# A change to a kernel

A Trainium2 kernel in Tile. Each change is traced through the code before it is run; then its result is given, and at the end why.

## The inputs

From the reference program:

~~~python
D_MODEL = 1024
BATCH = 1
SEQ = 512
DEPTH = 2
GRID_W = 64
CTX_LEN = 256
N_EVEN = (DEPTH + 1) // 2
N_ODD = DEPTH // 2
N_MOD = 6
D_FF = 4 * D_MODEL
HEAD_DIM = D_MODEL // 16
MLA_HEADS = 8
MLA_NOPE = HEAD_DIM
MLA_ROPE = HEAD_DIM // 2
MLA_V = HEAD_DIM
MLA_Q_LORA = 3 * D_MODEL // 8
MLA_KV_LORA = D_MODEL // 4
GQA_HEADS = 8
GQA_KV_HEADS = 2
GQA_DIM = HEAD_DIM
ATTN_PARTS = (MLA_Q_LORA, MLA_KV_LORA, MLA_ROPE,
              GQA_HEADS * GQA_DIM, GQA_KV_HEADS * GQA_DIM, GQA_KV_HEADS * GQA_DIM)
ATTN_IN = sum(ATTN_PARTS)
ATTN_SPLITS = tuple(sum(ATTN_PARTS[:i + 1]) for i in range(len(ATTN_PARTS) - 1))
MIX_WIDTH = MLA_HEADS * MLA_V + GQA_HEADS * GQA_DIM
ROPE_THETA = 10000.0
Q_BLOCK = 128
HYENA_ORDER = 2
HYENA_SHORT = 3
HYENA_BANDS = 8
HYENA_EMB = 1 + 2 * HYENA_BANDS
HYENA_FILTER_HIDDEN = 64
HYENA_FAST_DECAY = 0.3
HYENA_SLOW_DECAY = 1.5
HYENA_TARGET = 1e-2
EPS = 1e-6
kernel_name = "hybrid_mla_gqa_hyena_dit"
F32 = jnp.float32
~~~

The reference program's inputs, by name, type and shape:

~~~text
x: float32 [1, 512, 1024]
c: float32 [1, 1024]
ctx: float32 [1, 256, 1024]
c_ctx: float32 [1024]
w_mod: float32 [2, 1024, 6144]
b_mod: float32 [2, 6144]
norm1_g: float32 [2, 1024]
norm2_g: float32 [2, 1024]
mlp_w1: float32 [2, 1024, 4096]
mlp_w2: float32 [2, 4096, 1024]
a_w_in: float32 [1, 1024, 1440]
a_q_a_g: float32 [1, 384]
a_w_q_b: float32 [1, 384, 768]
a_kv_a_g: float32 [1, 256]
a_w_kv_b: float32 [1, 256, 1024]
a_q_norm_g: float32 [1, 64]
a_k_norm_g: float32 [1, 64]
a_w_out: float32 [1, 1024, 1024]
h_w_in: float32 [1, 1024, 3072]
h_conv_w: float32 [1, 3, 3072]
h_conv_b: float32 [1, 3072]
h_f_w1: float32 [1, 17, 64]
h_f_b1: float32 [1, 64]
h_f_w2: float32 [1, 64, 64]
h_f_b2: float32 [1, 64]
h_f_w3: float32 [1, 64, 64]
h_f_b3: float32 [1, 64]
h_f_freq: float32 [1, 3, 64]
h_f_w4: float32 [1, 64, 4096]
h_skip: float32 [1, 2, 1024]
h_w_out: float32 [1, 1024, 1024]
final_g: float32 [1024]
~~~

## The kernel

This version passes the check below. Parts that the changes do not touch are left out, as marked.

~~~python
import math
from itertools import chain
from contextlib import ExitStack
import numpy as np
import concourse.bass as bass
import concourse.tile as tile
from concourse import mybir
F32 = mybir.dt.float32
F32R = mybir.dt.float32r
AF = mybir.ActivationFunctionType
ALU = mybir.AluOpType
AX = mybir.AxisListType
P = 128
D, S, C, FF = 1024, 512, 256, 4096
L = S + C
KD = D // P
EPS = 1e-6
QL, KVL, RP, HD = 384, 256, 32, 64
NH = 8
SC_MLA = 1.0 / math.sqrt(96.0)
SC_GQA = 1.0 / math.sqrt(64.0)
MAGIC = 12582912.0
TWO_PI_HI = 6.28125
TWO_PI_LO = 2.0 * math.pi - TWO_PI_HI
HALVES = (slice(0, 256), slice(256, 512))
class Split:
    def __init__(self, hi, lo):
        self.hi, self.lo = hi, lo
    def __getitem__(self, key):
        return Split(self.hi[key], self.lo[key])
class Alias:
    def __init__(self, pool, names):
        self.pool, self.names = pool, names
    def tile(self, shape, dtype, name):
        slot, bufs = self.names[name]
        return self.pool.tile(shape, dtype, name=slot, bufs=bufs)
def f(ap):
    return ap.bitcast(F32)
class Kernel:
    def __init__(self, tc, a, out, dbg=None):
        self.tc, self.nc, self.a, self.out, self.dbg = tc, tc.nc, a, out, dbg or {}
        self.bg = []
    def dump(self, name, ap):
        if name in self.dbg:
            self.nc.sync.dma_start(out=self.dbg[name], in_=ap)
    def rows(self, ap):
        return ap[0].rearrange("(b p o) d -> o b p d", b=2, o=2)
    def tick(self, n=1):
        for _ in range(n):
            while self.bg:
                try:
                    next(self.bg[0])
                    break
                except StopIteration:
                    self.bg.pop(0)
    def zip_bg(self, *lists):
        qs = [list(q) for q in lists]
        while any(qs):
            for q in qs:
                while q:
                    try:
                        next(q[0])
                        break
                    except StopIteration:
                        q.pop(0)
            yield
    def drain(self):
        while self.bg:
            self.tick()
    def mm3(self, ps, w, x, first, last):
        mm = self.nc.tensor.matmul
        mm(ps, w.hi, x.hi, start=first, stop=False)
        mm(ps, w.hi, x.lo, start=False, stop=False)
        mm(ps, w.lo, x.hi, start=False, stop=last)
    def big(self):
        return self.psA.tile([P, 2, 512], F32, name="big")
    def sm(self):
        return self.psB.tile([P, 512], F32, name="sm")
    def split_w(self, r3, wp=None):
        nc = self.nc
        wp = wp or self.wp
        kt, n = r3.shape[1], r3.shape[2]
        hi = wp.tile([P, kt, n], F32R, name="whi")
        lo = wp.tile([P, kt, n], F32R, name="wlo")
        nc.scalar.copy(hi, r3)
        nc.vector.tensor_tensor(out=lo, in0=r3, in1=f(hi), op=ALU.subtract)
        return Split(hi, lo)
    def fetch(self, src, kt, n):
        raw = self.wp.tile([P, kt, n], F32, name="wraw")
        self.nc.sync.dma_start(out=raw, in_=src.rearrange("(k p) n -> p k n", p=P))
        return raw
    def weights(self, srcs, kt):
        raw = self.fetch(srcs[0], kt, srcs[0].shape[1])
        for i, src in enumerate(srcs):
            cur, n = raw, src.shape[1]
            if i + 1 < len(srcs):
                raw = self.fetch(srcs[i + 1], kt, srcs[i + 1].shape[1])
            yield [self.split_w(cur[:, :, m:min(m + P, n)]) for m in range(0, n, P)]
    def weight(self, src, kt, n, wps=(None, None)):
        raw = self.fetch(src, kt, n)
        return [self.split_w(raw[:, :, m:min(m + P, n)], wps[m // P]) for m in range(0, n, P)]
    def weight_heads(self, src, kt, heads, e0, en, per):
        raw = self.wp.tile([P, kt, heads, en], F32, name="wraw")
        v = src.rearrange("(k p) (h e) -> p k h e", p=P, e=per)
        for k in range(kt):
            self.nc.sync.dma_start(out=raw[:, k], in_=v[:, k, :, e0:e0 + en])
        return self.split_w(raw.rearrange("p k h e -> p k (h e)"))
    def split_to(self, dst, src, act=True, lo_eng=None):
        nc = self.nc
        if act:
            nc.scalar.copy(dst.hi, src)
        else:
            nc.vector.tensor_copy(dst.hi, src)
        (lo_eng or nc.vector).tensor_tensor(out=dst.lo, in0=src, in1=f(dst.hi), op=ALU.subtract)
    def newton(self, y, v, t, eng=None):
        V = self.nc.vector
        (eng or V).tensor_tensor(out=t, in0=y, in1=y, op=ALU.mult)
        V.scalar_tensor_tensor(out=t, in0=t, scalar=-0.5, in1=v, op0=ALU.mult, op1=ALU.mult)
        V.scalar_tensor_tensor(out=y, in0=t, scalar=1.5, in1=y, op0=ALU.add, op1=ALU.mult)
    def rsqrt_bcast(self, pool, ps, n, inv_n, tag, tmp=None):
        nc = self.nc
        y = pool.tile([P, n], F32, name=tag + "y")
        v = pool.tile([P, n], F32, name=tag + "v")
        t = pool.tile([P, n], F32, name=tmp or tag + "t")
        nc.scalar.activation(out=y, in_=ps, func=AF.Abs_reciprocal_sqrt, bias=self.epsc, scale=inv_n)
        nc.vector.tensor_scalar(out=v, in0=ps, scalar1=inv_n, scalar2=EPS, op0=ALU.mult, op1=ALU.add)
        self.newton(y, v, t)
        return y
    def constants(self):
        nc, a = self.nc, self.a
        cp = self.const
        cst = cp.tile([P, a["k_cst"].shape[1]], F32, name="cst")
# ... lines 133 to 135 left out
        self.ind = cst[:, 256:256 + 63].rearrange("p (j m) -> p j m", m=9)
        self.modL = [cst[:, 416 - 32 * b:544 - 32 * b] for b in range(4)]
        self.ones = cp.tile([P, P], F32, name="ones")
        nc.vector.memset(self.ones, 1.0)
        self.epsc = cp.tile([P, 1], F32, name="epsc")
        nc.vector.memset(self.epsc, EPS)
        self.epsc2 = cp.tile([P, 1], F32, name="epsc2")
    def conditioning(self, tp):
        nc, a = self.nc, self.a
        rows = lambda ap: ap.rearrange("(n p) -> n p", p=P)
        r = tp.tile([16, P], F32, name="crow")
# ... lines 147 to 149 left out
        ps = self.sm()
        nc.tensor.transpose(ps[:, 0:16], r, self.ident[0:16, 0:16])
        cc = self.const.tile([P, 16], F32, name="silu")
        nc.vector.tensor_copy(cc, ps[:, 0:16])
        self.silu = cc[:, 0:8]
        self.silu2 = lambda k: cc[:, k:k + 9:8]
    def vectors(self, tp):
# ... lines 157 to 159 left out
        A = tp.tile([P, P], F32, name="vA")
        B = tp.tile([P, P], F32, name="vB")
        Cv = tp.tile([32, P], F32, name="vC")
# ... lines 163 to 181 left out
        self.Acol = cp.tile([P, P], F32, name="Acol")
        self.Bcol = cp.tile([P, P], F32, name="Bcol")
        self.Ccol = cp.tile([P, 8], F32, name="Ccol")
        ps = self.big()[:, 0]
        nc.tensor.transpose(ps[:, 128:237], B[0:109], self.ident[0:109, 0:109])
        nc.vector.tensor_copy(self.Bcol[:, 0:109], ps[:, 128:237])
        nc.tensor.transpose(ps[:, 0:128], A, self.ident)
        nc.tensor.transpose(ps[:, 256:264], Cv[0:8], self.ident[0:8, 0:8])
        nc.vector.tensor_copy(self.Acol, ps[:, 0:128])
        nc.vector.tensor_copy(self.Ccol, ps[:, 256:264])
        B_ = self.Bcol
# ... lines 193 to 200 left out
    def mod_start(self, tp):
        nc, a = self.nc, self.a
        ps = [self.sm() for _ in range(4)]
        self.xnT = tp.tile([P, KD, L], F32, name="xnT")
        xs = []
        for k in range(KD):
            w = tp.tile([P, 2048], F32, name="wm", bufs=3)
            nc.sync.dma_start(out=w, in_=a["w_mod"][0, k * P:(k + 1) * P, 0:2048])
            if 1 <= k < 7:
                xt = tp.tile([P, D], F32, name="n0x", bufs=3)
                t = k - 1
                src = self.rows(a["x"])[t // 2, t % 2] if t < 4 else a["ctx"][0, (t - 4) * P:(t - 3) * P]
                nc.sync.dma_start(out=xt, in_=src)
                xs.append(xt)
            for n in range(4):
                nc.tensor.matmul(ps[n][0:2], self.silu2(k), w[:, 512 * n:512 * n + 512],
                                 start=(k == 0), stop=(k == KD - 1))
            if k >= 2:
                self.norm0(tp, k - 2, xs[k - 2])
        self.mod_ps = ps
    def norm0(self, tp, t, xt):
        nc = self.nc
        xn = tp.tile([P, D], F32, name="n0n", bufs=2)
        st = tp.tile([P, 4], F32, name="n0s", bufs=2)
# ... lines 225 to 230 left out
        for src, dst in ((xt, self.xT), (xn, self.xnT)):
# ... lines 232 to 234 left out
            for k in range(KD):
                nc.tensor.transpose(ps[:, k], src[:, k * P:(k + 1) * P], self.ident)
            o = dst[:, :, t * P:(t + 1) * P]
            if src is xt:
                nc.scalar.copy(o, ps)
            else:
                nc.vector.tensor_copy(o, ps)
    def mod_finish(self, tp):
        nc, ps, cp = self.nc, self.mod_ps, self.const
        rows = []
        for n in range(4):
            row = tp.tile([2, 512], F32, name=f"modrow{n}")
            if n % 2:
                nc.vector.tensor_copy(row, ps[n][0:2])
            else:
                nc.scalar.copy(row, ps[n][0:2])
            rows.append(row)
        pt = self.big()[:, 0]
        for m in range(16):
            nc.tensor.transpose(pt[:, 2 * m:2 * m + 2], rows[m // 4][:, 128 * (m % 4):128 * (m % 4) + 128],
                                self.ident[0:2, 0:2])
        ptv = pt[:, 0:32].rearrange("p (m v) -> p v m", v=2)
        self.shsc = []
        for v in range(2):
            t = cp.tile([P, 16], F32, name=f"shsc{v}")
# ... lines 260 to 263 left out
    def modulate0(self, h, v, cols):
        nc = self.nc
        for k in range(KD):
            sh, g = self.shsc[v][:, k:k + 1], self.shsc[v][:, 8 + k:9 + k]
            x = self.xnT[:, k, cols]
            nc.vector.tensor_scalar(out=x, in0=x, scalar1=g, scalar2=sh, op0=ALU.mult, op1=ALU.add)
            self.split_to(h[:, k], x)
    def mod_chunks(self, l, ms, res):
        nc, a = self.nc, self.a
        nm = len(ms)
        out = self.const.tile([P, nm, 8], F32, name=f"mod{l}_{ms[0]}")
        for i, m in enumerate(ms):
            res[m] = out[:, i]
        def gen():
            mb = self.mod_bufs
            R = self.const.tile([P, 4, 32], F32, name="modR", bufs=1)
            for i, m in enumerate(ms):
                acc = self.modp.tile([P, 1024], F32, name="modacc", bufs=1)
                for k in range(KD):
                    w = self.modp.tile([P, 1024], F32, name="modw", bufs=mb)
                    nc.sync.dma_start(out=w, in_=a["w_mod"][l, k * P:(k + 1) * P, m * D:(m + 1) * D])
                    s = self.silu[:, k:k + 1]
                    if m == 2 and l == 0:
                        nc.scalar.activation(out=w if k else acc, in_=w, func=AF.Identity, scale=s)
                        if k:
                            nc.gpsimd.tensor_tensor(out=acc, in0=acc, in1=w, op=ALU.add)
                    elif k == 0:
                        nc.vector.tensor_scalar(out=acc, in0=w, scalar1=s, scalar2=None, op0=ALU.mult)
                    else:
                        nc.vector.scalar_tensor_tensor(out=acc, in0=w, scalar=s, in1=acc, op0=ALU.mult, op1=ALU.add)
                    yield
                tr = self.modp.tile([P, 1024], F32, name="modw", bufs=mb)
                nc.vector.transpose(tr, acc)
                nc.vector.tensor_reduce(out=R[:, i], in_=tr.rearrange("p (b i) -> p b i", i=32),
                                        axis=AX.X, op=ALU.add)
                yield
            ps = self.sm()
            Rv = R.rearrange("p m (k b) -> p m k b", b=4)
            o = ps[:, 0:nm * 8].rearrange("p (m k) -> p m k", k=8)
            for b in range(4):
                nc.tensor.matmul(o, self.modL[b], Rv[:, 0:nm, :, b], start=(b == 0), stop=(b == 3))
            for i, m in enumerate(ms):
                nc.vector.tensor_tensor(out=out[:, i], in0=o[:, i], in1=self.bmod(l, m), op=ALU.add)
                if m in (1, 4):
                    self.fold_gain(out[:, i], self.n1g(l) if m == 1 else self.n2g(l))
            yield
        return gen()
    def fold_gain(self, sc, g):
        self.nc.vector.scalar_tensor_tensor(out=sc, in0=sc, scalar=1.0, in1=g, op0=ALU.add, op1=ALU.mult)
    def inv_rms(self, np_, cols):
# ... lines 314 to 316 left out
        acc = np_.tile([P, n], F32, name="nacc")
        for k in range(KD):
            s = acc if k == 0 else np_.tile([P, n], F32, name="nsq")
            nc.scalar.activation(out=s, in_=self.xT[:, k, cols], func=AF.Square)
            if 0 < k < KD - 1:
                nc.gpsimd.tensor_tensor(out=acc, in0=acc, in1=s, op=ALU.add)
        nc.tensor.matmul(ps, self.ones, acc, start=True, stop=False)
        nc.tensor.matmul(ps, self.ones, s, start=False, stop=True)
        return self.rsqrt_bcast(np_, ps, n, 1.0 / D, "n")
    def normT(self, np_, h, gcol, shcol, cols):
        nc = self.nc
        R = self.inv_rms(np_, cols)
        yield
        n = cols.stop - cols.start
        for k in range(KD):
            t = np_.tile([P, n], F32, name="nxr")
            u = np_.tile([P, n], F32, name="nu")
# ... lines 334 to 336 left out
            if k % 2:
                nc.scalar.activation(out=u, in_=t, func=AF.Identity, bias=shcol[:, k:k + 1])
            else:
                nc.vector.tensor_scalar(out=u, in0=t, scalar1=shcol[:, k:k + 1], scalar2=None, op0=ALU.add)
            (nc.gpsimd if k % 2 else nc.vector).tensor_tensor(out=h.lo[:, k, cols], in0=u, in1=f(h.hi[:, k, cols]), op=ALU.subtract)
    def new_h(self, hp):
        return Split(hp.tile([P, KD, S], F32R, name="h_hi"), hp.tile([P, KD, S], F32R, name="h_lo"))
    def rope(self, pool, out, src, cos, sin, mask, tag):
        nc = self.nc
        sh = pool.tile(list(src.shape), F32, name=tag + "sh")
        nc.vector.stream_shuffle(sh, src, mask)
        nc.gpsimd.tensor_tensor(out=out, in0=src, in1=cos, op=ALU.mult)
        nc.vector.tensor_tensor(out=sh, in0=sh, in1=sin, op=ALU.mult)
        nc.gpsimd.tensor_tensor(out=out, in0=sh, in1=out, op=ALU.add)
    def row_scale(self, ip, tp, ps, n, scale):
        nc = self.nc
        row = tp.tile([8, S], F32, name="srow")[0:n]
        nc.scalar.copy(row, ps[0:n])
        pt = self.sm()[:, 0:4 * n]
        for t in range(4):
            nc.tensor.transpose(pt[:, n * t:n * t + n], row[:, t * P:(t + 1) * P], self.ident[0:n, 0:n])
        y = ip.tile([P, 4 * n], F32, name=f"qry{n}")
        v, t_ = (tp.tile([P, 32], F32, name=nm)[:, 0:4 * n] for nm in ("qrv", "qrt"))
        nc.scalar.activation(out=y, in_=pt, func=AF.Abs_reciprocal_sqrt, bias=self.epsc)
        nc.vector.tensor_scalar(out=v, in0=pt, scalar1=EPS, scalar2=None, op0=ALU.add)
        self.newton(y, v, t_)
        nc.vector.tensor_scalar(out=y, in0=y, scalar1=scale, scalar2=None, op0=ALU.mult)
        return y.rearrange("p (t j) -> p t j", j=n)
    def attn_in(self, hl, hc, w0, gp, ip, tp):
        nc, a = self.nc, self.a
        w_in = a["a_w_in"][0]
        rt = tp.tile([P, 2, S], F32, name="ropet")
# ... lines 369 to 373 left out
        def flush(n=0):
            while len(later) > n:
                later.pop(0)()
        def block_done(fn=None, n=1):
            if fn:
                later.append(fn)
            flush(n)
            next(hidden, None)
            self.tick(3)
        def proj(ps, w, mn=P):
            for k in range(KD):
                self.mm3(ps[0:mn, 0, :], w[:, k], hl[:, k], k == 0, k == KD - 1)
            for k in range(KD):
                self.mm3(ps[0:mn, 1, 0:C], w[:, k], hc[:, k], k == 0, k == KD - 1)
        flat = lambda ps: ps.rearrange("p b n -> p (b n)")[:, 0:L]
        ws = self.weights([w_in[:, i:j] for i, j in ((928, 1184), (1184, 1440), (0, 256), (256, 384), (384, 640), (640, 672))], KD)
        pss = self.sm()
        self.gq = []
        for c in range(2):
            w = w0 if c == 0 else next(ws)
            if c == 0:
                p2 = [self.sm(), self.sm()]
                for k in range(KD):
                    for m in range(2):
                        self.mm3(p2[m], w[m][:, k], hl[:, k], k == 0, k == KD - 1)
            for m in range(2):
                j = 2 * c + m
                ps = p2[m] if c == 0 else self.sm()
                for k in range(KD):
                    if c:
                        self.mm3(ps, w[m][:, k], hl[:, k], k == 0, k == KD - 1)
                s = tp.tile([P, S], F32, name="sqS", bufs=2)
                nc.scalar.activation(out=s, in_=ps, func=AF.Square)
                q0 = tp.tile([P, S], F32, name="gq0")
                nc.scalar.activation(out=q0, in_=ps, func=AF.Identity, scale=self.Ccol[:, 6:7])
                block_done(lambda j=j, s=s: nc.tensor.matmul(pss[0:8], self.ind[:, j, 0:8], s, start=(j == 0), stop=(j == 3)), 2 if c == 0 else 1)
                q = gp.tile([P, S], F32, name=f"gq{j}")
                self.rope(tp, q, q0, rt[:, 0], rt[:, 1], m16, "rp")
                self.gq.append(q)
        w = next(ws)
        psk = self.big()
        proj(psk, w[0])
        gk = tp.tile([P, L], F32, name="prj", bufs=3)
        nc.scalar.copy(gk, flat(psk))
        sq = tp.tile([P, L], F32, name="sqL")
        nc.scalar.activation(out=sq, in_=gk, func=AF.Square)
        block_done()
        flush()
        self.qscale = [self.row_scale(ip, tp, pss, 8, SC_GQA)]
        psv = self.big()
        proj(psv, w[1])
        gvT = tp.tile([P, L], F32, name="prj", bufs=3)
        nc.scalar.copy(gvT, flat(psv))
        block_done()
        pr = self.big()
        for b, n in ((0, S), (1, C)):
            nc.tensor.matmul(pr[:, b, 0:n], self.bones, sq[:, b * S:b * S + n], start=True, stop=True)
        R = self.rsqrt_bcast(tp, flat(pr), L, 1.0 / HD, "r", "sqL")
        nc.vector.scalar_tensor_tensor(out=gk, in0=gk, scalar=self.Ccol[:, 7:8], in1=R,
# ... lines 433 to 436 left out
        for g in range(2):
            st = Split(gp.tile([P, L], F32R, name=f"gK{g}hi"), gp.tile([P, L], F32R, name=f"gK{g}lo"))
            o, x = slice(64 * g, 64 * g + 64), slice(64 - 64 * g, 128 - 64 * g)
            nc.scalar.copy(st.hi[o], gk[o])
            nc.vector.tensor_tensor(out=st.lo[o], in0=gk[o], in1=f(st.hi[o]), op=ALU.subtract)
            nc.scalar.copy(st.hi[x], f(st.hi[o]))
            nc.scalar.copy(st.lo[x], f(st.lo[o]))
            self.gK.append(st)
        self.gV = ip.tile([P, 6, 2, P], F32R, name="gV")
        def values():
            pv = self.big()
            pvf = pv.rearrange("p b n -> p (b n)")
            for t in range(6):
                nc.tensor.transpose(pvf[:, t * P:(t + 1) * P], gvT[:, t * P:(t + 1) * P], self.ident)
            pv4 = pvf[:, 0:L].rearrange("p (t g e) -> p t g e", t=6, g=2)
            nc.scalar.copy(self.gV[:, :, :, 0:64], pv4)
            nc.vector.tensor_tensor(out=self.gV[:, :, :, 64:128], in0=pv4, in1=f(self.gV[:, :, :, 0:64]),
                                    op=ALU.subtract)
        later.append(values)
        psc = self.sm()
        self.cq = Split(ip.tile([P, 3, S], F32R, name="cqhi"), ip.tile([P, 3, S], F32R, name="cqlo"))
        for c, n in ((0, 256), (1, 128)):
            w = next(ws)
            for mm in range(n // P):
# ... lines 461 to 464 left out
                s = tp.tile([P, S], F32, name="sqS", bufs=2)
                nc.scalar.activation(out=s, in_=ps, func=AF.Square)
                block_done(lambda m=m, s=s: nc.tensor.matmul(psc[0:1], self.ind[:, 4 + m, 8:9], s, start=(m == 0), stop=(m == 2)))
                q0 = tp.tile([P, S], F32, name="gq0")
                nc.scalar.activation(out=q0, in_=ps, func=AF.Identity, scale=self.qag(m))
                self.split_to(self.cq[:, m], q0)
        w = next(ws)
        ckv = []
        prs = self.big()
        for m in range(2):
            ps = self.big()
            proj(ps, w[m])
            t = tp.tile([P, L], F32, name="prj", bufs=3)
            nc.scalar.copy(t, flat(ps))
            sq = tp.tile([P, L], F32, name="sqL")
            nc.scalar.activation(out=sq, in_=t, func=AF.Square)
            def stat(m=m, sq=sq):
                for b, n in ((0, S), (1, C)):
                    nc.tensor.matmul(prs[:, b, 0:n], self.ones, sq[:, b * S:b * S + n], start=(m == 0), stop=(m == 1))
            block_done(stat)
            if m == 0:
                flush(1)
# ... lines 487 to 490 left out
        proj(ps, w[0], 32)
        block_done()
        flush()
        R = self.rsqrt_bcast(tp, flat(prs), L, 1.0 / KVL, "r", "sqL")
        self.ckv = Split(ip.tile([P, 2, L], F32R, name="ckvhi"), ip.tile([P, 2, L], F32R, name="ckvlo"))
# ... lines 496 to 499 left out
        rt = tp.tile([P, 2, S], F32, name="ropet")
        nc.sync.dma_start(out=rt, in_=a["k_rope"][:, 2:4])
        kr = tp.tile([32, L], F32, name="prj", bufs=3)
        nc.scalar.copy(kr, flat(ps)[0:32])
        self.rope(tp, kr[:, 0:S], kr[:, 0:S], rt[0:32, 0], rt[0:32, 1], m8, "rp")
        self.kr = Split(ip.tile([32, L], F32R, name="krhi"), ip.tile([32, L], F32R, name="krlo"))
        self.split_to(self.kr, kr)
        self.m8 = m8
    def score_tile(self, ap, score, scale_j, t):
# ... lines 509 to 512 left out
        sm = ap.tile([P, 4], F32, name="smx", bufs=12)
# ... lines 514 to 516 left out
        p = ap.tile([P, L], F32, name="prob", bufs=6)
# ... lines 518 to 521 left out
    def heads(self, ap, op, todo, last, bg=1):
        nc = self.nc
        def pair_steps(h, half, Ps, vsel):
            if half == 0:
                self.po = self.sm()
            po = self.po[:, 256 * half:256 * half + 256]
            pts = []
            def tr(i):
                pt = self.sm()
                for k2 in range(2):
                    for t in range(2):
                        nc.tensor.transpose(pt[:, 256 * k2 + t * P:256 * k2 + (t + 1) * P],
                                            Ps[t][:, (2 * i + k2) * P:(2 * i + k2 + 1) * P], self.ident)
                hi = ap.tile([P, S], F32R, name="pThi", bufs=3)
                lo = ap.tile([P, S], F32R, name="pTlo", bufs=3)
                self.split_to(Split(hi, lo), pt)
                pts.append((hi, lo))
            def pv(i):
                for k2 in range(2):
                    kt = 2 * i + k2
                    v = vsel(kt)
                    for x in pts[i]:
                        nc.tensor.matmul(po, v, x[:, 256 * k2:256 * k2 + 256],
                                         start=(kt == 0 and x is pts[i][0]), stop=(kt == 5 and x is pts[i][1]))
            for step in ("t0", None, "t1", "v0", "t2", "v1", "v2"):
                if step:
                    (tr if step[0] == "t" else pv)(int(step[1]))
                else:
                    yield
            if half == 1:
                r0 = 64 * (h % 2)
                if h % 2 == 0:
                    self.of = ap.tile([P, S], F32, name="ofull", bufs=2)
                of = self.of
                nc.scalar.copy(of[r0:r0 + 64], self.po[64:128])
                nc.vector.tensor_tensor(out=of[r0:r0 + 64], in0=self.po[0:64], in1=of[r0:r0 + 64], op=ALU.add)
                if h % 2 == 1:
                    O = Split(op.tile([P, S], F32R, name="Ohi"), op.tile([P, S], F32R, name="Olo"))
                    self.split_to(O, of, lo_eng=nc.vector if h == 7 else nc.gpsimd)
                    self.O[h // 2] = O
        def advance(g):
            if g is not None:
                next(g, None)
        for h, prepare in todo:
            score, sj, vsel = prepare()
            for half in range(2):
                back = self.pairs.pop(0) if len(self.pairs) >= 2 else None
                Ps = [self.score_tile(ap, score, sj, 2 * half)]
                advance(back)
                Ps.append(self.score_tile(ap, score, sj, 2 * half + 1))
                advance(back)
                self.pairs.append(pair_steps(h, half, Ps, vsel))
                if half == 0:
                    self.tick(bg)
        if last:
            while self.pairs:
                for _ in self.pairs.pop(0):
                    pass
                self.tick()
    def gqa(self, ap):
        nc = self.nc
        def prepare(h):
            j, h2, g = h // 2, h % 2, h // 4
            qs = ap.tile([P, S], F32R, name="qst", bufs=2)
            o, x = slice(64 * h2, 64 * h2 + 64), slice(64 - 64 * h2, 128 - 64 * h2)
            nc.scalar.copy(qs[o], self.gq[j][o])
            nc.vector.tensor_tensor(out=qs[x], in0=self.gq[j][o], in1=f(qs[o]), op=ALU.subtract)
            def score(s, t):
                q = qs[:, t * P:(t + 1) * P]
                for b, n in ((0, S), (1, C)):
                    sl = slice(b * S, b * S + n)
                    nc.tensor.matmul(s[:, b, 0:n], q, self.gK[g].hi[:, sl], start=True, stop=False)
                    nc.tensor.matmul(s[:, b, 0:n], q, self.gK[g].lo[:, sl], start=False, stop=True)
            return score, h, lambda kt: self.gV[:, kt, g]
        return [(8 + h, lambda h=h: prepare(h)) for h in range(NH)]
    def mla_values(self, mp, gp):
        nc, a = self.nc, self.a
        w_kv, w_q = a["a_w_kv_b"][0], a["a_w_q_b"][0]
        wv = self.weight_heads(w_kv, 2, NH, 64, 64, 128)
        V = mp.tile([P, 6, NH, P], F32R, name="mV")
        self.mV, self.qr = V, []
        for t in range(6):
            ps = self.sm()
            tok = slice(t * P, (t + 1) * P)
            pso = ps.rearrange("p (h e) -> p h e", h=NH)
            n = 0
            for k in range(2):
                for xx, ww in ((self.ckv.hi, wv.hi), (self.ckv.lo, wv.hi), (self.ckv.hi, wv.lo)):
                    nc.tensor.matmul(ps, xx[:, k, tok], ww[:, k], start=(n == 0), stop=(n == 5))
                    n += 1
            nc.scalar.copy(V[:, t, :, 0:64], pso)
            nc.vector.tensor_tensor(out=V[:, t, :, 64:128], in0=pso, in1=f(V[:, t, :, 0:64]), op=ALU.subtract)
            yield
        mrope = self.wp.tile([P, 4, S], F32, name="wraw")
        nc.sync.dma_start(out=mrope[:, 0:2], in_=a["k_rope"][:, 2:4])
        wr = self.weight_heads(w_q, 3, NH, 64, 32, 96)
        for g in range(2):
            ps = self.sm()
            for k in range(3):
                self.mm3(ps, wr[:, k, g * P:(g + 1) * P], self.cq[:, k], k == 0, k == 2)
            q0 = mrope[:, 2 + g]
            nc.scalar.copy(q0, ps)
            self.rope(gp, q0, q0, mrope[:, 0], mrope[:, 1], self.m8, "rm")
            s = Split(mp.tile([P, S], F32R, name=f"qr{g}hi"), mp.tile([P, S], F32R, name=f"qr{g}lo"))
            self.split_to(s, q0)
            self.qr.append(s)
            yield
    def mla(self, ap):
        nc, a = self.nc, self.a
# ... lines 631 to 633 left out
        def prepare(h):
            j = h // 2
            if h % 2 == 0:
                wk = self.weight_heads(w_kv[:, 256 * j:256 * j + 256], 2, 2, 0, 64, 128)
                wq = self.weight_heads(w_q[:, 192 * j:192 * j + 192], 3, 2, 0, 64, 96)
                psk = self.big()
                psq = self.sm()
                for b, n in ((0, S), (1, C)):
                    for k in range(2):
                        self.mm3(psk[:, b, 0:n], wk[:, k], self.ckv[:, k, b * S:b * S + n], k == 0, k == 1)
                for k in range(3):
                    self.mm3(psq, wq[:, k], self.cq[:, k], k == 0, k == 2)
                pkf = psk.rearrange("p b n -> p (b n)")[:, 0:L]
                for h2 in range(2):
                    hh = h + h2
                    r = slice(64 * h2, 64 * h2 + 64)
                    K = Split(ap.tile([96, L], F32R, name="mKhi", bufs=2), ap.tile([96, L], F32R, name="mKlo", bufs=2))
                    Q = Split(ap.tile([96, S], F32R, name="mQhi", bufs=2), ap.tile([96, S], F32R, name="mQlo", bufs=2))
                    self.split_to(K[0:64], pkf[r])
                    self.split_to(Q[0:64], psq[r])
                    hr = slice(32 * (hh % 4), 32 * (hh % 4) + 32)
                    for dst, src in ((K.hi[64:96], self.kr.hi), (K.lo[64:96], self.kr.lo),
                                     (Q.hi[64:96], qr[hh // 4].hi[hr]), (Q.lo[64:96], qr[hh // 4].lo[hr])):
                        nc.sync.dma_start(out=f(dst), in_=f(src))
                    self.mkq[hh] = K, Q
            K, Q = self.mkq[h]
            def score(s, t):
                q = Q[:, t * P:(t + 1) * P]
                for b, n in ((0, S), (1, C)):
                    self.mm3(s[:, b, 0:n], q, K[:, b * S:b * S + n], True, True)
            return score, 8, lambda kt: V[:, kt, h]
        return [(h, lambda h=h: prepare(h)) for h in range(NH)]
    def run(self, steps):
        for _ in steps:
            self.tick()
    def add_proj_steps(self, w_src, rows, gcol, rhs, cols=slice(0, S), kept=None):
        nc = self.nc
        kt = len(rows)
        n = cols.stop - cols.start
        for c in range(4):
            src = w_src[rows[0] * P:(rows[0] + kt) * P, 256 * c:256 * c + 256]
            w = kept[2 * c:2 * c + 2] if kept else [None, None]
            if not isinstance(w[0], Split):
                w = self.weight(src, kt, 256, w)
                if kept and kept[2 * c]:
                    kept[2 * c:2 * c + 2] = w
            for m in range(2):
# ... lines 681 to 685 left out
                nc.vector.scalar_tensor_tensor(out=xt, in0=ps, scalar=gcol[:, d:d + 1], in1=xt,
                                               op0=ALU.mult, op1=ALU.add)
                yield
    def project_norm_project(self, proj, norm, h, weights):
        A, B = HALVES
# ... lines 691 to 709 left out
    def mlp_up(self, l, h, mp, g, first=()):
        nc, a = self.nc, self.a
        H = []
        def act(ps):
            r = mp.tile([P, S], F32, name="mr", bufs=2)
            nc.scalar.activation(out=r, in_=ps, func=AF.Relu)
            s = mp.tile([P, S], F32, name="ms", bufs=2)
            nc.vector.scalar_tensor_tensor(out=s, in0=ps, scalar=0.0, in1=r, op0=ALU.max, op1=ALU.mult)
            hh = Split(mp.tile([P, S], F32R, name="mHhi", bufs=9), mp.tile([P, S], F32R, name="mHlo", bufs=9))
            self.split_to(hh, s)
            H.append(hh)
            self.tick()
        w1 = a["mlp_w1"][l][:, g * D:(g + 1) * D]
        for ps in first:
# ... lines 724 to 731 left out
        return H
    def mlp_down(self, l, H, gcol, g, cols=slice(0, S), kept=None):
        return self.add_proj_steps(self.a["mlp_w2"][l], list(range(8 * g, 8 * g + 8)), gcol, lambda k: H[k], cols, kept)
    def sine(self, fp, ps, bcol, fcol):
        V = self.nc.vector
        y = fp.tile([P, L], F32, name="prj", bufs=3)[0:64, 0:S]
        t = fp.tile([P, L], F32, name="prj", bufs=3)[0:64, 0:S]
        V.tensor_scalar(out=y, in0=ps, scalar1=bcol, scalar2=fcol, op0=ALU.add, op1=ALU.mult)
        V.tensor_scalar(out=t, in0=y, scalar1=1.0 / (2.0 * math.pi), scalar2=MAGIC, op0=ALU.mult, op1=ALU.add)
        V.tensor_scalar(out=t, in0=t, scalar1=MAGIC, scalar2=None, op0=ALU.subtract)
        V.scalar_tensor_tensor(out=y, in0=t, scalar=-TWO_PI_HI, in1=y, op0=ALU.mult, op1=ALU.add)
        V.scalar_tensor_tensor(out=y, in0=t, scalar=-TWO_PI_LO, in1=y, op0=ALU.mult, op1=ALU.add)
        V.tensor_scalar(out=y, in0=y, scalar1=3.1415925, scalar2=-3.1415925, op0=ALU.min, op1=ALU.max)
        self.nc.scalar.activation(out=y, in_=y, func=AF.Sin)
        return y
    def load_tables(self, pool, names):
        nc, a = self.nc, self.a
        order = {"CET": 0, "SET": 1, "CO": 2, "SO": 3, "CE": 4, "SE": 5}
        res = {}
        for n in names:
            i = order[n]
            hi = pool.tile([P, 2, 256], F32R, name=n + "hi", bufs=1)
            lo = pool.tile([P, 2, 256], F32R, name=n + "lo", bufs=1)
            nc.gpsimd.dma_start(out=hi, in_=a["k_dft"][:, i, 0])
            nc.gpsimd.dma_start(out=lo, in_=a["k_dft"][:, i, 1])
            res[n] = Split(hi, lo)
        return res
    def filter_mlp(self, fp, cp):
        nc, a = self.nc, self.a
        ft = fp.tile([P, L], F32, name="prj", bufs=3)[0:17, 0:S]
        ws = fp.tile([P, L], F32, name="sqL")
# ... lines 763 to 768 left out
        for i, w in enumerate((w1, w2, w3)):
            yield
            ps = self.sm()
            nc.tensor.matmul(ps[0:64], w, h, start=True, stop=True)
            h = self.sine(fp, ps[0:64], self.Ccol[0:64, i:i + 1], self.Ccol[0:64, 3 + i:4 + i])
        self.dump("h3", h)
        self.h3 = cp.tile([P, S], F32R, name="h3st", bufs=1)
        nc.scalar.copy(self.h3[0:64], h)
        nc.vector.tensor_tensor(out=self.h3[64:128], in0=h, in1=f(self.h3[0:64]), op=ALU.subtract)
        yield
    def filter_unit(self, fp, T, n, c, kdst):
        nc, a = self.nc, self.a
        ch = slice(256 * c, 256 * c + 256)
        wf = fp.tile([64, 2, 256], F32, name="w4raw", bufs=1)
        for dr in range(2):
            nc.sync.dma_start(out=wf[:, dr], in_=a["h_f_w4"][0][:, (dr * 2 + n) * D + 256 * c:(dr * 2 + n) * D + 256 * c + 256])
        win = fp.tile([P, 4, 256], F32, name="win", bufs=1)
        nc.sync.dma_start(out=win, in_=a["k_win"][:, :, ch])
        skip = fp.tile([P, 256], F32, name="skip")
        nc.scalar.dma_start(out=skip, in_=a["h_skip"][0, n:n + 1, ch].broadcast_to([P, 256]))
        eo, spl = [], []
        for i, op in enumerate((ALU.add, ALU.subtract)):
            ws = fp.tile([64, 256], F32, name="w4s")
            nc.vector.tensor_tensor(out=ws, in0=wf[:, 0], in1=wf[:, 1], op=op)
            w2 = Split(fp.tile([P, 256], F32R, name="w4hi"), fp.tile([P, 256], F32R, name="w4lo"))
            nc.scalar.copy(w2.hi[0:64], ws)
            nc.vector.tensor_tensor(out=w2.lo[0:64], in0=ws, in1=f(w2.hi[0:64]), op=ALU.subtract)
            nc.scalar.copy(w2.hi[64:128], f(w2.hi[0:64]))
            nc.scalar.copy(w2.lo[64:128], f(w2.lo[0:64]))
            e = fp.tile([P, 4, 256], F32, name=f"eo{i}", bufs=1)
            for t2 in range(2):
                ps = self.sm()
                for tt in range(2):
# ... lines 802 to 804 left out
                    o = ps[:, 256 * tt:256 * tt + 256]
                    nc.tensor.matmul(o, lhs, w2.hi, start=True, stop=False)
                    nc.tensor.matmul(o, lhs, w2.lo, start=False, stop=True)
                nc.vector.tensor_tensor(out=e[:, 2 * t2:2 * t2 + 2], in0=ps.rearrange("p (t n) -> p t n", t=2),
# ... lines 809 to 812 left out
        sq = fp.tile([P, 4, 256], F32, name="eohi", bufs=2)
        sq2 = fp.tile([P, 4, 256], F32, name="eolo", bufs=2)
# ... lines 815 to 820 left out
        v = fp.tile([P, 256], F32, name="fv")
        y = fp.tile([P, 256], F32, name="fy")
        t_ = fp.tile([P, 256], F32, name="ft")
# ... lines 824 to 830 left out
        for i in range(2):
            s = Split(fp.tile([P, 4, 256], F32R, name="eohi", bufs=2), fp.tile([P, 4, 256], F32R, name="eolo", bufs=2))
# ... lines 833 to 839 left out
        for i, (te, to) in enumerate((("CET", "CO"), ("SET", "SO"))):
# ... lines 841 to 848 left out
            ka = fp.tile([P, 2, 256], F32, name="ka")
            kb = fp.tile([P, 2, 256], F32, name="kb")
# ... lines 851 to 855 left out
            K = fp.tile([P, 2, 512], F32, name="Kout")
# ... lines 857 to 862 left out
    def hyena_conv(self, hp, T, u, K):
# ... lines 864 to 872 left out
        tl = lambda n, b=1: hp.tile([P, 512], F32, name=n, bufs=b)
        V, G, A = nc.vector, nc.gpsimd, nc.scalar
        tt = lambda e, o, x, y, op: e.tensor_tensor(out=o, in0=x, in1=y, op=op)
        cb, sb = tl("fcb"), tl("fsb")
        A.copy(cb, ps["CO"])
        A.copy(sb, ps["SO"])
        Ur1, Ur2, Us1, Us2 = tl("Ur1"), tl("Ur2"), tl("Us1"), tl("Us2")
        tt(V, Ur1, ps["CET"], cb, ALU.add)
        tt(V, Ur2, ps["CET"], cb, ALU.subtract)
        tt(V, Us1, ps["SET"], sb, ALU.add)
        tt(V, Us2, sb, ps["SET"], ALU.subtract)
        Y = []
        for Ur, Us, kr, ks in ((Ur1, Us1, 0, 2), (Ur2, Us2, 1, 3)):
            Yr, t2 = tl("fsb" if kr else "fcb"), tl("ftmp", 2)
            tt(V, Yr, Ur, K[:, kr], ALU.mult)
            tt(V, t2, Us, K[:, ks], ALU.mult)
            tt(G, Ur, Ur, K[:, ks], ALU.mult)
            tt(V, Us, Us, K[:, kr], ALU.mult)
            tt(V, Yr, Yr, t2, ALU.subtract)
            tt(V, Ur, Ur, Us, ALU.add)
            Y.append((Yr, Ur))
        (Yr1, Ys1), (Yr2, Ys2) = Y
        res = {}
        for nm, x, y, op in (("CE", Yr1, Yr2, ALU.add), ("SE", Ys1, Ys2, ALU.subtract),
                             ("CO", Yr1, Yr2, ALU.subtract), ("SO", Ys1, Ys2, ALU.add)):
            t = tl("fcmb", 2)
            tt(V, t, x, y, op)
            s = Split(hp.tile([P, 512], F32R, name="P%shi" % nm, bufs=1), hp.tile([P, 512], F32R, name="P%slo" % nm, bufs=1))
# ... lines 901 to 903 left out
    def hyena(self, h, zp, first, open_hp, kdram, gcol, finish):
        nc, a = self.nc, self.a
        w_in, w_out = a["h_w_in"][0], a["h_w_out"][0]
        Z, Y = {}, {}
        def shorts(c, nm, base, m, ps):
            ct = (base + 256 * c) // P + m
            t = zp.tile([P, S], F32, name="z" + nm, bufs=2)
            nc.scalar.activation(out=t, in_=ps, func=AF.Identity, bias=self.cb(ct), scale=self.cw(1, ct))
            for o0, i0, n, tap in ((1, 256, 255, 0), (0, 256, 256, 2), (256, 0, 256, 0), (256, 1, 255, 2)):
                nc.vector.scalar_tensor_tensor(out=t[:, o0:o0 + n], in0=ps[:, i0:i0 + n], scalar=self.cw(tap, ct),
                                               in1=t[:, o0:o0 + n], op0=ALU.mult, op1=ALU.add)
            Z[c][nm].append(t)
        def project(c, parts):
            z = Z.setdefault(c, {})
            for nm, base in parts:
                col = base + 256 * c
                w = self.weight(w_in[:, col:col + 256], KD, 256)
                z[nm] = []
                for m in range(2):
                    ps = self.sm()
                    for k in range(KD):
                        self.mm3(ps, w[m][:, k], h[:, k], k == 0, k == KD - 1)
                    shorts(c, nm, base, m, ps)
                    yield
        def chunk(c):
            z = Z[c]
            u = Split(hp.tile([P, 4, 256], F32R, name="uhi", bufs=1), hp.tile([P, 4, 256], F32R, name="ulo", bufs=1))
            x1 = hp.tile([P, 4, 256], F32, name="x1T", bufs=1)
            for nm in ("v", "x1"):
                for o in range(2):
                    ps = self.sm()
                    for tt in range(2):
                        for m in range(2):
                            nc.tensor.transpose(ps[:, 256 * tt + m * P:256 * tt + (m + 1) * P],
                                                z[nm][m][:, 256 * o + 128 * tt:256 * o + 128 * tt + 128], self.ident)
                    pv = ps.rearrange("p (t n) -> p t n", t=2)
                    if nm == "v":
                        self.split_to(u[:, 2 * o:2 * o + 2], pv)
                    else:
                        nc.scalar.copy(x1[:, 2 * o:2 * o + 2], pv)
            K = hp.tile([P, 4, 512], F32, name="Kin", bufs=1)
            nc.sync.dma_start(out=K, in_=kdram[0][c])
            yield 1
            Pm = self.hyena_conv(hp, T, u, K)
            yield 2
            u = Split(hp.tile([P, 4, 256], F32R, name="uhi", bufs=1), hp.tile([P, 4, 256], F32R, name="ulo", bufs=1))
            for o, tabs in ((0, ("CE", "SE")), (1, ("CO", "SO"))):
# ... lines 951 to 958 left out
                t = hp.tile([P, 2, 256], F32, name="y1", bufs=2)
# ... lines 960 to 962 left out
            K = hp.tile([P, 4, 512], F32, name="Kin", bufs=1)
            nc.sync.dma_start(out=K, in_=kdram[1][c])
            yield 3
            Pm = self.hyena_conv(hp, T, u, K)
            yield 4
            for m in range(2):
                ps = self.sm()
# ... lines 970 to 976 left out
                t = hp.tile([P, 2, 256], F32, name="y1", bufs=2)
                nc.vector.tensor_tensor(out=t, in0=ps.rearrange("p (o m) -> p o m", o=2), in1=z["x2"][m].rearrange("p (o m) -> p o m", o=2), op=ALU.mult)
                s = Split(hp.tile([P, S], F32R, name="yhi", bufs=6), hp.tile([P, S], F32R, name="ylo", bufs=6))
                self.split_to(s, t.rearrange("p o m -> p (o m)"))
                Y[2 * c + m] = s
        wo = lambda r0, r1, cols=slice(0, S), kept=None: self.add_proj_steps(
            w_out, list(range(r0, r1)), gcol, lambda k: Y[r0 + k], cols, kept)
        Z[0] = {"v": []}
# ... lines 985 to 987 left out
        T = self.load_tables(hp, ("CET", "SET", "CO", "SO", "CE", "SE"))
        for _ in project(0, (("x1", 0),)):
            pass
        for c in range(4):
            other = chain(project(c, (("x2", 1024),)),
                          project(c + 1, (("v", 2048), ("x1", 0))) if c < 3 else wo(0, 6))
            for n in chunk(c):
                for _ in range((0, 1, 2, 1, 2)[n] if c < 3 else (0, 1, 3, 2, 4)[n]):
                    next(other, None)
            for _ in other:
# ... lines 998 to 1002 left out
    def final(self, fp, hf):
        nc = self.nc
        yield
        R = self.inv_rms(fp, hf)
        yield
        xn = fp.tile([P, KD, 256], F32, name="fxn", bufs=1)
        for k in range(KD):
            nc.vector.scalar_tensor_tensor(out=xn[:, k], in0=self.xT[:, k, hf], scalar=self.fing(k), in1=R,
                                           op0=ALU.mult, op1=ALU.mult)
        yield
        for b in range(2):
            yield
            res = fp.tile([P, D], F32, name="fo")
            for h in range(2):
                ps = self.sm()
                for k4 in range(4):
                    nc.tensor.transpose(ps[:, k4 * P:(k4 + 1) * P], xn[:, 4 * h + k4, b * P:(b + 1) * P], self.ident)
                if h:
                    nc.scalar.copy(res[:, 512:1024], ps)
                else:
                    nc.vector.tensor_copy(res[:, 0:512], ps)
            nc.sync.dma_start(out=self.rows(self.out)[hf.start // 256, b], in_=res)
    def build(self, stage=99):
        tc, nc, a = self.tc, self.nc, self.a
        pool = tc.tile_pool
        with ExitStack() as es:
            E = es.enter_context
# ... lines 1030 to 1032 left out
            kd = [[dram.tile([P, 4, 512], F32, name=f"kd{n}_{c}") for c in range(4)] for n in range(2)]
            self.xT = E(pool(name="pers", bufs=1, side="right")).tile([P, KD, S], F32, name="xT")
# ... lines 1035 to 1040 left out
            with pool(name="hp0", bufs=1) as hp0:
# ... lines 1042 to 1046 left out
                with pool(name="setup", bufs=1, side="right") as tp:
# ... lines 1048 to 1052 left out
                    hl, hc = (Split(hp0.tile([P, KD, n], F32R, name=nm + "_hi"), hp0.tile([P, KD, n], F32R, name=nm + "_lo"))
                              for nm, n in (("hl", S), ("hc", C)))
                    self.modulate0(hl, 0, slice(0, S))
                    self.modulate0(hc, 1, slice(S, L))
                if stage == 1:
                    self.dump("hl", f(hl.hi))
                ip_es = E(ExitStack())
                ip = ip_es.enter_context(pool(name="ip", bufs=1, side="right"))
                gp_es = E(ExitStack())
                gp = gp_es.enter_context(pool(name="gp", bufs=1, side="right"))
                with pool(name="inp", bufs=1) as tp:
                    self.attn_in(hl, hc, w0, gp, ip, tp)
                mod_es.close()
            if stage == 1:
                return
            self.pairs = []
            op_es = E(ExitStack())
            op = op_es.enter_context(pool(name="op", bufs=5))
            with pool(name="mp", bufs=1) as mp, pool(name="ap", bufs=1) as ap:
                wo = a["a_w_out"][0]
                with pool(name="gx", bufs=1) as gx:
                    self.bg += [self.mla_values(mp, gx)]
                    self.tick(1)
                    self.heads(ap, op, self.gqa(ap), False)
                    self.drain()
                gp_es.close()
                with pool(name="kq", bufs=1) as kq:
                    todo = self.mla(kq)
                    self.heads(ap, op, todo[:1], False)
                    self.heads(ap, op, [], False)
                    self.bg = [self.add_proj_steps(wo, (4, 5, 6, 7), m0[2], lambda k: self.O[4 + k])]
                    self.heads(ap, op, todo[1:], True, 1)
                    self.drain()
            ip_es.close()
            hp_es = E(ExitStack())
            hp = hp_es.enter_context(pool(name="hp", bufs=1, side="right"))
            np_es = E(ExitStack())
            wx = np_es.enter_context(pool(name="wx", bufs=2, side="right"))
            np_ = np_es.enter_context(pool(name="np", bufs=2, side="right"))
# ... lines 1092 to 1106 left out
            with pool(name="mlp", bufs=1) as mp:
                with ExitStack() as bg_es:
                    for g in range(4):
                        H = self.mlp_up(0, h, mp, g, () if g else first)
                        if g == 0:
# ... lines 1112 to 1114 left out
                            T = self.load_tables(fp, ("CET", "SET", "CO", "SO"))
# ... lines 1116 to 1137 left out
            def open_hy():
                np_es.close()
                hy.append(hy_es.enter_context(pool(name="hy", bufs=1)))
                return hy[0]
            def finish(proj):
                h = self.new_h(hp)
                np_ = Alias(hy[0], {"nacc": ("Ur1", 1), "nsq": ("ftmp", 2), "ny": ("Us1", 1), "nv": ("Us2", 1),
                                    "nt": ("Ur2", 1), "nxr": ("fcmb", 2), "nu": ("y1", 2)})
                wx = (Alias(hy[0], {"whi": ("uhi", 1), "wlo": ("ulo", 1)}),
                      Alias(hy[0], {"whi": ("x1T", 1), "wlo": ("Kin", 1)}))
                return h, self.project_norm_project(
                    proj, lambda hf: self.normT(np_, h, m1[4], m1[3], hf), h,
                    lambda: self.weight(a["mlp_w1"][1][:, 0:256], KD, 256, wx))
# ... lines 1151 to 1155 left out
            with pool(name="mlp", bufs=1, side="right") as mp:
                H = self.mlp_up(1, h, mp, 0, first)
                for g in range(3):
                    self.run(self.mlp_down(1, H, m1[5], g))
                    H = self.mlp_up(1, h, mp, g + 1)
                with pool(name="fin", bufs=2) as fp, pool(name="kept", bufs=6) as kp:
                    kept = [kp] * 6 + [None] * 2
                    A, B = HALVES
# ... lines 1164 to 1168 left out
def _r12(x):
    u = np.ascontiguousarray(x, np.float32).view(np.uint32).astype(np.uint64)
    u = (u + 0x7FF + ((u >> 12) & 1)) >> 12 << 12
    return u.astype(np.uint32).view(np.float32)
def _tables():
# ... lines 1174 to 1177 left out
    cst[64:128, 192:256] = 1.0
    ind = np.zeros((P, 7, 9), np.float32)
    for j in range(4):
        ind[0:64, j, 2 * j] = 1.0 / HD
        ind[64:128, j, 2 * j + 1] = 1.0 / HD
    ind[:, 4:7, 8] = 1.0 / QL
    cst[:, 256:319] = ind.reshape(P, 63)
    for p in range(P):
        cst[p, 416 + p % 32] = 1.0
    t["k_cst"] = cst
    tok = np.concatenate([np.arange(0, S, 2), np.arange(1, S, 2)])
    row, col = tok // 64, tok % 64
    rope = np.zeros((P, 4, S), np.float32)
    for i, w in enumerate((HD, RP)):
        nf = w // 4
        inv = (np.float32(10000.0) ** (-np.arange(nf, dtype=np.float32) / np.float32(nf))).astype(np.float32)
        for p in range(P):
            e = p % w
            pos = row if e < w // 2 else col
            ang = pos.astype(np.float32) * inv[e % nf]
            rope[p, 2 * i] = np.cos(ang.astype(np.float64))
            rope[p, 2 * i + 1] = np.sin(ang.astype(np.float64)) * (-1.0 if e % (w // 2) < nf else 1.0)
    t["k_rope"] = rope
    th = 2.0 * np.pi * (np.arange(256)[:, None] + 0.5) / 1024.0
# ... lines 1202 to 1220 left out
_INS = ["x", "c", "ctx", "c_ctx", "w_mod", "b_mod", "norm1_g", "norm2_g", "mlp_w1", "mlp_w2", "a_w_in",
# ... lines 1222 to 1224 left out
def kernel(**inputs):
    import concourse.bacc as _bacc
    from concourse.bass_utils import run_bass_kernel_spmd as _run
    nc = _bacc.Bacc("TRN2", target_bir_lowering=False, num_devices=1)
    arrays, aps = {}, {}
    data = {n: np.ascontiguousarray(inputs[n]) for n in _INS}
    data.update(_tables())
    for name, arr in data.items():
        arrays[f"in_{name}"] = arr
        aps[name] = nc.dram_tensor(f"in_{name}", arr.shape, mybir.dt.from_np(arr.dtype), kind="ExternalInput").ap()
    out = nc.dram_tensor("out_0", (1, S, D), F32, kind="ExternalOutput").ap()
# ... lines 1236 to 1240 left out
~~~

## The check

Each version is built for the chip and then run in the instruction-level simulator with its race detector on. The run must end, and the outputs must be finite and agree with the reference within bounds. A version can fail by a data race, a semaphore race, a deadlock, NaN or inf, wrong values, a read of memory that it has not written, or a refusal by the build. The simulator fills memory that was never written with NaN and refuses most reads of bytes that still belong to an earlier tile. Tile gives a tile its slot at its first write; tiles of one tag take their slots in the order in which the code first writes them, while other ready work may be reordered; a deadlock over slots is found when the kernel is built.

## Change 1, to the kernel above

~~~diff
--- before.py
+++ after.py
@@ -350,7 +350,7 @@
         nc.gpsimd.tensor_tensor(out=out, in0=sh, in1=out, op=ALU.add)
     def row_scale(self, ip, tp, ps, n, scale):
         nc = self.nc
-        row = tp.tile([8, S], F32, name="srow")[0:n]
+        row = tp.tile([P, S], F32, name="sqS", bufs=2)[0:n]
         nc.scalar.copy(row, ps[0:n])
         pt = self.sm()[:, 0:4 * n]
         for t in range(4):
@@ -407,9 +407,11 @@
                 q0 = tp.tile([P, S], F32, name="gq0")
                 nc.scalar.activation(out=q0, in_=ps, func=AF.Identity, scale=self.Ccol[:, 6:7])
                 block_done(lambda j=j, s=s: nc.tensor.matmul(pss[0:8], self.ind[:, j, 0:8], s, start=(j == 0), stop=(j == 3)), 2 if c == 0 else 1)
-                q = gp.tile([P, S], F32, name=f"gq{j}")
+                q = gp.tile([P, S], F32, name=f"gq{j}") if j else q0
                 self.rope(tp, q, q0, rt[:, 0], rt[:, 1], m16, "rp")
                 self.gq.append(q)
+                if j == 0:
+                    self.qs = [self.stack_query(gp, h, f"qs{h}", 1) for h in range(2)]
         w = next(ws)
         psk = self.big()
         proj(psk, w[0])
@@ -578,14 +580,19 @@
                 for _ in self.pairs.pop(0):
                     pass
                 self.tick()
+    def stack_query(self, pool, h, name, bufs):
+        nc = self.nc
+        q, h2 = self.gq[h // 2], h % 2
+        qs = pool.tile([P, S], F32R, name=name, bufs=bufs)
+        o, x = slice(64 * h2, 64 * h2 + 64), slice(64 - 64 * h2, 128 - 64 * h2)
+        nc.scalar.copy(qs[o], q[o])
+        nc.vector.tensor_tensor(out=qs[x], in0=q[o], in1=f(qs[o]), op=ALU.subtract)
+        return qs
     def gqa(self, ap):
         nc = self.nc
         def prepare(h):
-            j, h2, g = h // 2, h % 2, h // 4
-            qs = ap.tile([P, S], F32R, name="qst", bufs=2)
-            o, x = slice(64 * h2, 64 * h2 + 64), slice(64 - 64 * h2, 128 - 64 * h2)
-            nc.scalar.copy(qs[o], self.gq[j][o])
-            nc.vector.tensor_tensor(out=qs[x], in0=self.gq[j][o], in1=f(qs[o]), op=ALU.subtract)
+            g = h // 4
+            qs = self.qs[h] if h < 2 else self.stack_query(ap, h, "qst", 2)
             def score(s, t):
                 q = qs[:, t * P:(t + 1) * P]
                 for b, n in ((0, S), (1, C)):
@@ -1073,7 +1080,9 @@
                 with pool(name="gx", bufs=1) as gx:
                     self.bg += [self.mla_values(mp, gx)]
                     self.tick(1)
-                    self.heads(ap, op, self.gqa(ap), False)
+                    todo = self.gqa(ap)
+                    self.heads(ap, op, todo[:1], False, 0)
+                    self.heads(ap, op, todo[1:], False, 1)
                     self.drain()
                 gp_es.close()
                 with pool(name="kq", bufs=1) as kq:
~~~

### Trace

1. The hunks in order.
 - `row_scale`: `row` moves from tag `srow` ([8, 512] F32, 2 KiB per partition) to tag `sqS` ([128, 512], two slots), still sliced `[0:n]`.
 - `attn_in`: for j = 0, `q` is `q0` (pool `tp`, tag `gq0`) instead of a `gp` tile; after the append, two F32R tiles `qs0` and `qs1` are made in `gp`.
 - `stack_query`: new method holding the copy and subtract that stood in `prepare`.
 - `gqa.prepare`: heads 0 and 1 take `self.qs[h]`, the others call `stack_query(ap, h, "qst", 2)`.
 - `build`: the GQA heads run as `todo[:1]` with bg 0, then `todo[1:]` with bg 1.

2. Slots of `sqS`. The requests run j0, j1, j2, j3, `row`, then m0, m1, m2 of the `cq` loop. With two slots these are 0,1,0,1,0,1,0,1. Can `row` overwrite squares that a statistics matmul still needs? `row` takes slot 0 from j2. Before `self.row_scale(ip, tp, pss, 8, SC_GQA)` the code runs `block_done()` and `flush()`, so the matmuls of j2 and j3 are already traced as readers of their tiles. The release of j2 depends on all its accessors, and `nc.scalar.copy(row, ps[0:n])` waits for it. The copy also needs `pss` complete, so its inputs all come earlier. No cycle arises.

3. After `row`, m0 takes slot 1, whose reader (j3) is flushed, and m1 takes slot 0 after the transposes that read `row`. Those transposes follow the copy directly and need one `sm` bank for `pt`, as before. A second call of `row_scale` for `psc` falls in left-out lines 487 to 490, if anywhere. At the printed `flush(1)` after `stat`, `later` holds at most `stat`, so m2's statistics matmul has been issued; a `row` there would take slot 0 from m1, whose matmul is earlier still.

4. Deferred readers at c = 0. After j1, `later` may hold the lambdas of j0 and j1, because n is 2. At j2 the activation writing `s` needs slot 0 and is traced ahead of j0's matmul, which `block_done(..., 1)` pops afterwards. That matmul needs only j0's square and `pss`, so it is ready work and can be ordered ahead. The diff adds no dependency from that matmul onto anything later: `row` comes after all four.

5. Rows of `row`. The tile has 128 partitions but only 0 to n-1 are written. The transposes read `row[:, t * P:(t + 1) * P]`, where `row` is already the slice `[0:n]`, with `self.ident[0:n, 0:n]`. Unwritten or older rows are never read.

6. Rope in place, j = 0. `out` and `src` are both `q0`. The order is `stream_shuffle(sh, src, mask)`, `out = src*cos` on GpSimd, `sh *= sin`, `out = sh + out`. Does the product destroy what the shuffle needs? The shuffle reads `q0` first, and Tile records the write-after-read between VectorE and GpSimd. Nothing reads the original `src` after the product. The elementwise product has input and output at identical addresses. Values are those of the separate tile.

7. Lifetime of `q0`. Tag `gq0` in `tp` has one slot (`pool(name="inp", bufs=1)`). At j = 1, the new `q0` is first written by `nc.scalar.activation(out=q0, in_=ps, ...)`. The readers of the old one are the rope and both `stack_query` calls, all traced at the end of the j = 0 iteration. The new write waits for them; they need only `qs0`, `qs1` and `rpsh`, so the wait ends. The name `gq0` in `gp` no longer exists, and pools are separate in any case.

8. Does anything read `self.gq[0]` after that? `stack_query` indexes `self.gq[h // 2]`. Calls at j = 0 use h = 0 and 1, index 0, with the list already holding it because the append precedes. Later calls run h = 2 to 7, indices 1 to 3, all `gp` tiles. `prepare` takes `self.qs[h] if h < 2`, so index 0 is not touched in the heads phase. No other printed reader of `self.gq` exists; the left-out lines of `attn_in` cannot be checked.

9. Operands of `stack_query`. For h = 0: o = 0:64, x = 64:128; for h = 1 the reverse. ScalarE writes `qs[o]`; VectorE reads `q[o]` and `f(qs[o])`, which start in the same quadrant, so the Trainium skill's hang condition on two SBUF inputs in different quadrants is absent. The output covers x, so all 128 partitions are written before the score matmul. F32R rounding on write is the same as in the old block.

10. Lifetime of `qs0` and `qs1`: in `gp`, one slot each, allocated once. Their readers are the score matmuls of heads 0 and 1. `gp_es.close()` comes after `heads` and `drain`, and every score is emitted inside `heads`, even though the last pair generators remain pending.

11. Split of `heads`. `self.pairs`, `self.po`, `self.of` and `self.O` are attributes, so units continue across the two calls: at unit i ≥ 2 unit i-2 is popped and advanced twice. The first call makes units 0 and 1 and pops none; the second starts at unit 2 and pops unit 0, as in one call. `last` is False in both.

12. Background. `mla_values` has 6 + 2 = 8 yields. If it is alone in `self.bg`, calls are 1 from `tick(1)`, 0 for head 0, then 7 for heads 1 to 7: 8 in all, so its last rope and `self.qr.append(s)` are done, and `drain()` ends it. Before, the ninth call only met its end. If older entries stood first, `drain()` would finish the rest before `gx` closes. At the drain u14 and u15 are pending but not begun, so no `po` bank is held.

13. Space. In `attn_in`, `tp` loses 2 KiB and `gp` gains 4 - 2 = 2 KiB, so the sum is unchanged. In the GQA phase there is a net 2 KiB more, since `gq0` leaves and two stacks enter. The pool depths of `wp` and `const` are in left-out lines, so the total cannot be formed. This remains the one open risk.

14. Weighing. The riskiest new access is the reuse of `q0` as `gq[0]`; `qs = self.qs[h] if h < 2 else ...` together with `h // 2` closes it, as every read precedes j = 1's write. The `sqS` sharing is closed by `flush()` before `row_scale`. No fault was found in the printed lines; a pass is forecast, with a space refusal as the remaining chance.

Verdict before the run: it passes the check (chance of passing: 84 in 100).

### Result

The version passed the check.

## Why change 1 passed

A near version was refused by the build:

~~~text
ValueError: Not enough space for pool "inp" with 32.25 kb per partition, max_allocated=0 in MemoryType.SB. There was 30.96875 kb per partition left
  Pool allocated at kernel.py:1071
  line 1247, in kernel: Kernel(tc, aps, out).build()
  line 1036, in build: with ExitStack() as es:
~~~

From that version to this one:

~~~diff
--- before.py
+++ after.py
@@ -351,5 +351,5 @@
     def row_scale(self, ip, tp, ps, n, scale):
         nc = self.nc
-        row = tp.tile([8, S], F32, name="srow")[0:n]
+        row = tp.tile([P, S], F32, name="sqS", bufs=2)[0:n]
         nc.scalar.copy(row, ps[0:n])
         pt = self.sm()[:, 0:4 * n]
@@ -407,5 +407,5 @@
                 q0 = tp.tile([P, S], F32, name="gq0")
                 nc.scalar.activation(out=q0, in_=ps, func=AF.Identity, scale=self.Ccol[:, 6:7])
-                block_done(lambda j=j, s=s: nc.tensor.matmul(pss[0:8], self.ind[:, j, 0:8], s, start=(j == 0), stop=(j == 3)), 1)
+                block_done(lambda j=j, s=s: nc.tensor.matmul(pss[0:8], self.ind[:, j, 0:8], s, start=(j == 0), stop=(j == 3)), 2 if c == 0 else 1)
                 q = gp.tile([P, S], F32, name=f"gq{j}") if j else q0
                 self.rope(tp, q, q0, rt[:, 0], rt[:, 1], m16, "rp")
@@ -607,5 +607,4 @@
         wv = self.weight_heads(w_kv, 2, NH, 64, 64, 128)
         V = mp.tile([P, 6, NH, P], F32R, name="mV")
-        yield
         self.mV, self.qr = V, []
         for t in range(6):
@@ -1081,5 +1080,5 @@
                 with pool(name="gx", bufs=1) as gx:
                     self.bg += [self.mla_values(mp, gx)]
-                    self.tick(2)
+                    self.tick(1)
                     todo = self.gqa(ap)
                     self.heads(ap, op, todo[:1], False, 0)
~~~

The tightest place is SBUF space in the pool `inp`. The tiles `qs0` and `qs1` add 2 x 2 KiB to `gp`, while `if j else q0` drops the 2 KiB tile `gq0` there. `gp` therefore grows by 2 KiB while `inp` is open beside it.

The near version already has the stacked queries and the reuse of `q0`, but keeps `row = tp.tile([8, S], F32, name="srow")[0:n]`. Eight rows of 512 F32 still reserve 2 KiB on every partition. The message gives 32.25 KiB wanted and 30.96875 KiB left, so 1.28125 KiB is missing. Moving `row` to the two-slot tag `sqS` removes the tag `srow`: 30.25 KiB wanted, 0.71875 KiB to spare (computed, not printed by any run).

The rule that decides is the allocator's: every tag's slots must fit in what is left per partition. It comes from the message; that fewer partitions still cost the full bytes is Bass's allocation rule.

Sharing `sqS` is safe because j3's `block_done` issues the statistics matmul of j2, and `flush()` that of j3, before `row_scale` is called, so `row` can take j2's slot.

On a chip. No chip run of this version is shown, and a pass in the simulator leaves that open.

The trace in hindsight. The forecast was right. Step 13 decided it: `tp` loses 2 KiB, `gp` gains 4 - 2 = 2 KiB, "so the sum is unchanged". The near version's numbers agree: without the `srow` saving, 1.28125 KiB is missing. Steps 2 and 3 close the slot sharing, and the slot and tick counts of steps 2, 11 and 12 recount correctly.

Step 7 is false in "they need only `qs0`, `qs1` and `rpsh`": the rope also reads `rt[:, 0]`, `rt[:, 1]`, made before the loop, so the conclusion stands. Step 4 in the same way leaves out the constant `self.ind` in "needs only j0's square and `pss`", and step 10 leaves out the subtract in `stack_query`, which also reads `qs0` and `qs1`; neither changes its conclusion.

The open doubt in step 13, the total in the GQA phase with 2 KiB more, is settled for the build by the pass. Steps 3, 8, 12 and 13 touched left-out lines and said so or left the case open.

To carry over. When a change adds tiles to one pool while another pool is open beside it, add up the per-partition bytes of both, counting a tile of few rows at its full free size. When a tile then joins a shared tag to save space, check that the earlier holder's deferred readers are issued before the new tile's first write, or need nothing that comes after it.
